# A change to a kernel

A Trainium2 kernel in Tile. Each change is traced through the code before it is run; then its result is given, and at the end why.

## The inputs

From the reference program:

~~~python
D_MODEL = 1024
BATCH = 1
SEQ = 256
DEPTH = 1
HEAD_DIM = 64
ROT_DIM = HEAD_DIM // 4
ROPE_THETA = 500000.0
QBLK = 128
DA_HEADS = 4
DA_V_DIM = 2 * HEAD_DIM
DA_QK_W = DA_HEADS * 2 * HEAD_DIM
DA_V_W = DA_HEADS * DA_V_DIM
DIL_PAIRS = ((128, 1), (512, 4), (2048, 16))
DIL_GROUPS = len(DIL_PAIRS)
DIL_HEADS = 8
DIL_W = DIL_HEADS * HEAD_DIM
IN_COLS = 2 * DA_QK_W + DA_V_W + 3 * DIL_GROUPS * DIL_W + 2 * D_MODEL
N_EXPERTS = 32
TOP_K = 4
D_FF = D_MODEL
SWIGLU_ALPHA = 1.702
SWIGLU_LIMIT = 7.0
MOE_BLK = 128
DN_ALPHA = (2 * DEPTH) ** 0.25
DN_BETA = (8 * DEPTH) ** -0.25
EPS = 1e-5
kernel_name = "hybrid_diffattn_dilated_moe_deepnorm"
_drawn_inputs = setup_inputs
def setup_inputs(seed: int = 0) -> dict:
    key = jax.random.key(seed)
    ks = jax.random.split(key, 24)
    f32 = jnp.float32
    L = DEPTH
    def nrm(k, shape, scale):
        return jax.random.normal(k, shape, f32) * scale
    return {
        "x": nrm(ks[0], (BATCH, SEQ, D_MODEL), 1.0),
        "w_in": nrm(ks[1], (L, D_MODEL, IN_COLS), D_MODEL ** -0.5),
        "b_gate": nrm(ks[2], (L, 2 * D_MODEL), 0.02),
        "lam_q1": nrm(ks[3], (L, HEAD_DIM), 0.1),
        "lam_k1": nrm(ks[4], (L, HEAD_DIM), 0.1),
        "lam_q2": nrm(ks[5], (L, HEAD_DIM), 0.1),
        "lam_k2": nrm(ks[6], (L, HEAD_DIM), 0.1),
        "subln_g": 1.0 + nrm(ks[7], (L, DA_V_DIM), 0.02),
        "w_oa": nrm(ks[8], (L, DA_V_W, D_MODEL), DA_V_W ** -0.5),
        "w_ob": nrm(ks[9], (L, DIL_W, D_MODEL), DIL_W ** -0.5),
        "w_o": nrm(ks[10], (L, D_MODEL, D_MODEL), DN_BETA * D_MODEL ** -0.5),
        "ln1_g": 1.0 + nrm(ks[11], (L, D_MODEL), 0.02),
        "ln1_b": nrm(ks[12], (L, D_MODEL), 0.02),
        "w_router": nrm(ks[13], (L, D_MODEL, N_EXPERTS), D_MODEL ** -0.5),
        "b_router": nrm(ks[14], (L, N_EXPERTS), 0.01),
        "w_gu": nrm(ks[15], (L, N_EXPERTS, D_MODEL, 2 * D_FF), D_MODEL ** -0.5),
        "b_gu": nrm(ks[16], (L, N_EXPERTS, 2 * D_FF), 0.02),
        "w_down": nrm(ks[17], (L, N_EXPERTS, D_FF, D_MODEL), DN_BETA * D_FF ** -0.5),
        "b_down": nrm(ks[18], (L, N_EXPERTS, D_MODEL), 0.02),
        "ln2_g": 1.0 + nrm(ks[19], (L, D_MODEL), 0.02),
        "ln2_b": nrm(ks[20], (L, D_MODEL), 0.02),
    }
def setup_inputs(seed=0):
    import zlib
    import numpy as np
    out = dict(_drawn_inputs(seed))
    spreads = {}
    factors = {'b_gate': 7.744,
     'lam_q1': 4.492,
     'lam_k1': 3.65,
     'lam_q2': 8.0,
     'subln_g': 5.358,
     'b_router': 4.492,
     'b_gu': 8.0,
     'b_down': 6.44,
     'ln2_g': 2.835,
     'ln2_b': 2.949}
    for name, (base, spread) in spreads.items():
        noise = np.random.default_rng([zlib.crc32(name.encode()), seed]).standard_normal(out[name].shape)
        drawn = base * np.exp(spread * noise) if base else spread * noise
        out[name] = __import__('jax').numpy.asarray(drawn.astype(out[name].dtype))
    for name, factor in factors.items():
        out[name] = (out[name] * factor).astype(out[name].dtype)
    return out
~~~

## The kernel

This version passes the check below. Parts that the changes do not touch are left out, as marked.

~~~python
from contextlib import ExitStack
import concourse.bass as bass
import concourse.tile as tile
from concourse import mybir
from concourse._compat import with_exitstack
F32 = mybir.dt.float32
F32R = mybir.dt.float32r
BF = mybir.dt.bfloat16
I32 = mybir.dt.int32
U32 = mybir.dt.uint32
AF = mybir.ActivationFunctionType
OP = mybir.AluOpType
AX = mybir.AxisListType
PSUM = bass.MemoryType.PSUM
T = 256
D = 1024
NE = 32
# ... lines 18 to 22 left out
SCHED = [(0, 1), (1, 1)]
# ... lines 24 to 63 stand in the diff
    att = ExitStack()
    mp = mix.enter_context(tc.tile_pool(name="mp", bufs=1, side="right"))
    ws = mix.enter_context(tc.tile_pool(name="ws", bufs=4, side="right"))
    ap = att.enter_context(tc.tile_pool(name="ap", bufs=1, side="left"))
# ... lines 68 to 73 stand in the diff
    csr = mp.tile([128, NE], F32, name="csr")
# ... lines 75 to 78 left out
    bc = mp.tile([128, D], F32, tag="bc", name="bgate")
    xh = mp.tile([128, 8, T], F32R, tag="ah", name="xh")
    xl = mp.tile([128, 8, T], F32R, tag="al", name="xl")
    def split(h, l, src):
        nc.scalar.copy(h, src)
        nc.vector.tensor_tensor(l, src, h.bitcast(F32), op=OP.subtract)
    for k in range(8):
        split(xh[:, k], xl[:, k], xt[:, k])
# ... lines 87 to 116 stand in the diff
        q = sc.tile([128, 2, 512], F32, tag="q", name="q", bufs=2)
        for t in range(2):
            nc.scalar.copy(q[:, t], acc[t])
        qv = q.rearrange("p t (h e) -> p t h e", e=64)
# ... lines 121 to 129 stand in the diff
            nc.gpsimd.tensor_tensor(qv[:, t, :, 0:16], ra[:, t], rb[:, t], op=OP.add)
        qT = ap.tile([128, 4, T], F32, tag="qkT", name="qT", bufs=6)
        def flip():
# ... lines 133 to 139 left out
    def proj_v(i):
        acc = proj(i)
# ... lines 142 to 149 left out
    slg = ap.tile([128, 128], F32, name="slg")
# ... lines 151 to 157 left out
    nc.vector.tensor_scalar(lsum[:, 2:3], lsum[:, 0:1], lsum[:, 1:2], LAMBDA_INIT, op0=OP.subtract, op1=OP.add)
# ... lines 159 to 169 stand in the diff
        for c in range(2):
            s = ps1.tile([128, 2, T], F32, tag="s", name="s", bufs=2)
# ... lines 172 to 179 left out
        for c in range(2):
            for t in range(2):
                i = 2 * c + t
                nc.scalar.activation(e[:, c, t], e[:, c, t], AF.Exp, bias=st[:, 4 + i:5 + i], scale=0.125,
                                     accum_out=st[:, 8 + i:9 + i])
# ... lines 185 to 194 left out
        nc.scalar.copy(aT, p)
        o = ps1.tile([128, 2, 128], F32, tag="s", name="o", bufs=2)
# ... lines 197 to 213 stand in the diff
        kg.append(proj_qk(4 + 3 * g))
        vg.append(proj_v(5 + 3 * g))
    for c in range(4):
        o = ps1.tile([128, 2, 128], F32, tag="acc", name="o", bufs=4)
        for t in range(2):
            ts = slice(t * 128, t * 128 + 128)
# ... lines 220 to 225 left out
            for j in range(2):
                e = sc.tile([128, 512], F32, tag="e", name="ed", bufs=2)
                st = sc.tile([128, 4], F32, tag="std", name="std", bufs=3)
# ... lines 229 to 237 left out
                eT.append(sc.tile([128, 4, 128], F32, tag="pT", name="eT"))
                nc.scalar.copy(eT[j], p)
            for k in range(4):
                v = (vg[0][:, 0], vg[0][:, 1], vg[1][:, t], vg[2][:, t])[k]
# ... lines 242 to 248 stand in the diff
    lncol = cp.tile([128, 2, 8], F32, name="lncol")
    nc.sync.dma_start(lncol, lnc)
    nc.sync.dma_start(brow, bcast(b_r))
    nc.gpsimd.tensor_tensor(wrg, wr, lncol[:, 0][:, :, None].to_broadcast([128, 8, NE]), op=OP.mult)
# ... lines 253 to 288 stand in the diff
        proj_gate(2 * b, bc)
        proj_gate(2 * b + 1, bc)
        acc = accs()
        w = wchunk(16 + b)
        for c in range(2):
# ... lines 294 to 305 stand in the diff
                    h = mh[:, 4 * c:4 * c + 4, t * 128:t * 128 + 128]
                    nc.scalar.activation(h, p, AF.Copy, scale=0.5)
# ... lines 308 to 312 left out
    for k in range(8):
        nc.tensor.matmul(p[:, 1], cst[:, C_ONE:C_ONE + 1].to_broadcast([128, 128]), wrg[:, k], start=k == 0,
# ... lines 315 to 341 stand in the diff
        filled[0] += 1
# ... lines 343 to 361 stand in the diff
            hl = pieces(w, [k], [c], fresh)[k, c]
# ... lines 363 to 366 left out
    tixf = cp.tile([128, 2, 4], F32)
    mkb = cp.tile([128, 2, NE], BF)
# ... lines 369 to 376 stand in the diff
        zs = x1[:, t, c * 512:c * 512 + 512]
        nc.vector.scalar_tensor_tensor(zs, zs, ALPHA, acc[t][c], op0=OP.mult, op1=OP.add)
# ... lines 379 to 398 left out
        zT = ws.tile([128, 4, 128], F32, tag="wh", name="zT") if t else zT0[:, c]
        nc.scalar.copy(zT, p)
        return zT
    def logits(lt, zT, c):
# ... lines 403 to 409 stand in the diff
        lp = ps1.tile([128, NE], F32, tag="tp", name="lp", bufs=2)
        nc.tensor.matmul(lp, lts, cst[:, C_FOLD:C_FOLD + NE], start=True, stop=True)
# ... lines 412 to 421 left out
    def ranks(t):
        if t:
            nc.tensor.matmul(pr[:, 1], ones, mkb[:, 0], start=True, stop=False)
        nc.tensor.matmul(pr[:, t], tri, mkb[:, t], start=not t, stop=True)
# ... lines 426 to 432 stand in the diff
            nc.tensor.matmul(xg0p[k // 2][:, k % 2], x1[:, t, k * 128:k * 128 + 128], oh0[:, t],
                             start=t == 0 and k % 2 == 0, stop=t == 1, skip_group_check=True)
    def first_out(i):
        for u in range(2):
# ... lines 437 to 451 stand in the diff
        for k in ks:
            three(acc[t][c], mh, ml, hls[k, c], 4 + k, t, False, k == 3)
# ... lines 454 to 477 left out
    logits(lt[1], z10, 0)
    ranks(0)
# ... lines 480 to 494 stand in the diff
    for i in range(2):
        first_rows(1, [2 * i, 2 * i + 1])
        first_out(i)
    def second_rows():
        for i in range(2, 4):
            first_rows(1, [2 * i, 2 * i + 1])
# ... lines 501 to 507 stand in the diff
        f()
        for d in waiting:
            d[0] -= 1
        due = [d for d in waiting if d[0] <= 0]
        waiting[:] = [d for d in waiting if d[0] > 0]
        for d in due:
            d[1]()
    def later(delay, f):
        waiting.append([delay, f])
# ... lines 517 to 541 stand in the diff
            for t in range(2):
                nc.tensor.transpose(p[:, t], og[:, t], ident)
# ... lines 544 to 551 stand in the diff
                for t in range(2):
                    nc.tensor.matmul(p[:, i, 0:n], x1[:, t, (k + i) * 128:(k + i) * 128 + 128], oh[:, t, 0:n],
                                     start=t == 0, stop=t == 1)
# ... lines 555 to 606 stand in the diff
                    add_to_y(ogT[:, t], dn, t, n)
# ... lines 608 to 621 stand in the diff
    def add_to_y(lhs, rhs, t, n):
        nc.tensor.matmul(y[t][n], lhs, rhs, start=(t, n) not in touched, stop=False, skip_group_check=True)
# ... lines 624 to 631 stand in the diff
    perm = cp.tile([NE, NE], F32)
    oc = cp.tile([128, 2, NE], F32)
    order = cp.tile([128, NE], I32)
    gw = cp.tile([128, 2, 4], F32)
    gs = cp.tile([128, 8], F32)
# ... lines 637 to 643 stand in the diff
    cnt = cp.tile([128, 1], F32)
# ... lines 645 to 676 left out
    def sort_d():
        p = ps1.tile([128, 4, NE], F32, tag="tp", name="prs", bufs=2)
        for j in range(4):
# ... lines 680 to 689 stand in the diff
        for c in range(2):
# ... lines 691 to 696 stand in the diff
            nc.gpsimd.tensor_scalar(ov[:, 2], ov[:, 0], 64.0 * m, None, op0=OP.is_gt)
            nc.gpsimd.tensor_tensor(ov[:, 1], ov[:, 1], ov[:, 2], op=OP.add)
        nc.gpsimd.memset(cums, 0.0)
        nc.gpsimd.tensor_copy(cums[:, 0, 1:], ov[:, 1])
        for m in range(5):
            s = 1 << m
            a, b = cums[:, m % 2], cums[:, (m + 1) % 2]
            nc.gpsimd.tensor_copy(b[:, 1:1 + s], a[:, 1:1 + s])
# ... lines 705 to 713 stand in the diff
    later(6, sort_c)
    later(8, sort_d)
# ... lines 716 to 735 stand in the diff
                later(2 + 2 * t + n, lambda t=t, n=n: (add_to_y(rgT[:, 2 + t], bdn[:, n * 512:n * 512 + 512], t, n),
                                           add_to_y(aid, x1[:, t, n * 512:n * 512 + 512], t, n)))
    stt = [cp.tile([128, 2, 6], F32, tag="bns", name="bns", bufs=2) for _ in range(2)]
    mv = [cp.tile([128, 5], F32, tag="mv", name="mv", bufs=2) for _ in range(2)]
    def last_norm(t, n):
        nc.vector.bn_stats(stt[t][:, n], y[t][n])
# ... lines 742 to 769 stand in the diff
    with tc.If(n_over > 0):
        with tc.For_i(0, n_over, 1):
            sel = wk.tile([128, 3, NE], F32, tag="og", name="sel")
            val = cp.tile([128, 8], F32, tag="val", name="val")
# ... lines 774 to 779 left out
            for i, row in enumerate([oc[:, 0], sel[:, 1], rgs[:, 0], rgs[:, 1], rgs[:, 2], rgs[:, 3]]):
                nc.vector.tensor_tensor_reduce(sel[:, 2], sel[:, 0], row, scale=1.0, scalar=0.0, op0=OP.mult,
                                               op1=OP.add, accum_out=val[:, i:i + 1])
            nc.vector.tensor_copy(ei, val[:, 0:1])
# ... lines 784 to 806 stand in the diff
            for t in range(2):
                last_norm(t, n)
# ... lines 809 to 826 left out
def _layout(inputs):
    import numpy as np
    tok = np.arange(T)
    order = np.argsort((tok % 4) * 64 + (tok // 4 % 4) * 16 + tok // 16)
# ... lines 831 to 838 left out
    a["b_gate"] = inputs["b_gate"][0]
# ... lines 840 to 870 stand in the diff
    c[:NE, C_KEYC] = key
    c[:NE, C_ECOL] = e
    c[:, C_POS:C_POS + NE] = [r for r, _ in SCHED]
    c[:, C_NH] = -0.5
# ... lines 875 to 881 stand in the diff
    m[:, :, 0:256][k <= q] = 0.0
    m[:, :, 256:512][(k <= q) & (q - k <= 128)] = 0.0
    ks = order.reshape(2, 1, 128)
    m[:, :, 512:640][(ks <= q) & ((q - ks) % 4 == 0)] = 0.0
# ... lines 886 to 893 stand in the diff
    from concourse.bass_utils import run_bass_kernel_spmd
    laid, order = _layout({k: np.asarray(v) for k, v in inputs.items()})
    nc = bacc.Bacc("TRN2", target_bir_lowering=False, num_devices=1)
    arrays, args = {}, []
    for name in _ARGS:
        a = np.ascontiguousarray(laid[name])
        arrays[f"in_{name}_dram"] = a
        args.append(nc.dram_tensor(f"in_{name}_dram", a.shape, mybir.dt.from_np(a.dtype), kind="ExternalInput").ap())
    args.append(nc.dram_tensor("out_0_dram", (2, 128, D), F32, kind="ExternalOutput").ap())
# ... lines 903 to 909 left out
~~~

## The check

Each version is built for the chip and then run in the instruction-level simulator with its race detector on. The run must end, and the outputs must be finite and agree with the reference within bounds. A version can fail by a data race, a semaphore race, a deadlock, NaN or inf, wrong values, a read of memory that it has not written, or a refusal by the build. The simulator fills memory that was never written with NaN and refuses most reads of bytes that still belong to an earlier tile. Tile gives a tile its slot at its first write; tiles of one tag take their slots in the order in which the code first writes them, while other ready work may be reordered; a deadlock over slots is found when the kernel is built.

## Change 1, to the kernel above

~~~diff
--- before.py
+++ after.py
@@ -24,40 +24,46 @@
 for _i in range(2, NE):
     SCHED.append((TWO[_i], 2) if _i in TWO else (_i + 4 - sum(p < _i for p in TWO), 1))
 NST = 2
-C_ID, C_TRI, C_IO0, C_IO1 = 0, 128, 256, 384
-C_CC, C_SS = 512, 544
-C_KEY, C_POS, C_CAP = 576, 608, 640
-C_KEYC, C_ECOL = 672, 673
-C_NH, C_IOE, C_FOLD, C_ONE = 674, 675, 707, 739
-NCONST = 740
+LATE = 20
+ORDER = [list(range(8)) + [8, 10, 9, 11], list(range(12))]
+LAST = [1] * 10 + [2, 4]
+C_ID, C_IO = 0, 128
+C_KEY, C_POS, C_CAP, C_IOE, C_FOLD = 256, 288, 320, 352, 384
+C_KEYC, C_ECOL, C_NH, C_ONE = 416, 417, 418, 419
+NCONST = 420
+C_TRI, C_CC, C_SS = 0, 128, 160
+NFIRST = 192
 @with_exitstack
-def layer(ctx: ExitStack, tc: tile.TileContext, x_tok, x_t, wmix, b_gate, lam, subln, ln, lnc, w_r, b_r,
-          wg0, wg1, wg2, wg3, wd0, wd1, b_down, consts, masks, out):
+def layer(ctx: ExitStack, tc: tile.TileContext, x_tok, x_t, wmix, b_gate, lam, subln, ln, lnc, w_r, b_r, *rest):
     nc = tc.nc
+    EW, (b_down, consts, first, masks, out) = rest[:12], rest[12:]
     def bcast(ap):
         return bass.AP(tensor=ap.tensor, offset=ap.offset, ap=[[0, 128]] + [list(a) for a in ap.ap])
     cp = ctx.enter_context(tc.tile_pool(name="cp", bufs=1, side="left"))
-    ringa = ctx.enter_context(tc.tile_pool(name="ringa", bufs=3, side="left"))
+    ringa = ctx.enter_context(tc.tile_pool(name="ringa", bufs=6, side="left"))
     xp = ctx.enter_context(tc.tile_pool(name="xp", bufs=1, side="right"))
     gp = ctx.enter_context(tc.tile_pool(name="gp", bufs=1, side="right"))
     xt = ringa.tile([128, 8, T], F32, tag="slot", name="xt")
-    w0 = ringa.tile([128, 4096], F32, tag="slot", name="w")
-    for k in range(0, 8, 2):
-        nc.sync.dma_start(xt[:, k:k + 2], x_t[:, k:k + 2])
-        nc.sync.dma_start(w0[:, k * 512:k * 512 + 1024], wmix[0, :, k * 512:k * 512 + 1024])
+    chunk0 = [ringa.tile([128, 2064], F32, tag="slot", name="w") for _ in range(2)]
+    for k0, k1 in ((0, 1), (1, 2), (2, 4), (4, 6), (6, 8)):
+        nc.sync.dma_start(xt[:, k0:k1], x_t[:, k0:k1])
+        nc.sync.dma_start(chunk0[k0 // 4][:, k0 % 4 * 512:(k0 % 4 + k1 - k0) * 512], wmix[0, :, k0 * 512:k1 * 512])
+    x1 = xp.tile([128, 2, D], F32)
+    def wchunk(i):
+        if i == 0:
+            return chunk0
+        w = [ringa.tile([128, 2064], F32, tag="slot", name="w") for _ in range(2)]
+        for h in range(2):
+            nc.sync.dma_start(w[h][:, 0:2048], wmix[i, :, h * 2048:h * 2048 + 2048])
+        return w
+    chunk1 = wchunk(1)
     cst = cp.tile([128, NCONST], F32)
     nc.sync.dma_start(cst, consts)
     ident = cst[:, C_ID:C_ID + 128]
     mhalf = cst[:, C_NH:C_NH + 1]
-    x1 = xp.tile([128, 2, D], F32)
-    def wchunk(i):
-        if i == 0:
-            return w0
-        w = ringa.tile([128, 4096], F32, tag="slot", name="w")
-        nc.sync.dma_start(w, wmix[i])
-        return w
+    lrow = cp.tile([32, 128], F32)
+    nc.sync.dma_start(lrow, ln)
     tri = cp.tile([128, 128], BF)
-    nc.vector.tensor_copy(tri, cst[:, C_TRI:C_TRI + 128])
     ones = cp.tile([128, 128], BF)
     nc.vector.memset(ones, 1.0)
     mix = ExitStack()
@@ -68,6 +74,9 @@
     sc = att.enter_context(tc.tile_pool(name="sc", bufs=2, side="left"))
     ps1s = ExitStack()
     ps1 = ps1s.enter_context(tc.tile_pool(name="ps1", bufs=1, space=PSUM))
+    cs1 = ap.tile([128, NFIRST], F32)
+    nc.sync.dma_start(cs1, first)
+    nc.vector.tensor_copy(tri, cs1[:, C_TRI:C_TRI + 128])
     msk = ap.tile([128, 2, 768], F32)
     wr = mp.tile([128, 8, NE], F32, name="wr")
     brow = mp.tile([128, NE], F32, name="brow")
@@ -87,30 +96,26 @@
     lsum = cp.tile([128, 4], F32)
     scr = sc.tile([128, 64], F32, tag="ya", name="scr")
     pending = []
-    def product(ah, al, w, kk, n, outs):
-        def go(k0, first, last):
-            wv = w.rearrange("p (k n) -> p k n", k=kk)
-            for k in range(kk):
-                if k == kk * 3 // 4:
-                    while pending:
-                        pending.pop(0)()
-                for c in range(n // 512):
-                    cs = slice(0, 512)
-                    h = ws.tile([128, 512], F32R, tag="wh", name="wh")
-                    l = ws.tile([128, 512], F32R, tag="wl", name="wl")
-                    split(h, l, wv[:, k, c * 512:c * 512 + 512])
-                    for t in range(2):
-                        ts = slice(t * 128, t * 128 + 128)
-                        st, en = first and k == 0, last and k == kk - 1
-                        o = outs[t][c]
-                        nc.tensor.matmul(o, ah[:, k0 + k, ts], h[:, cs], start=st, stop=False)
-                        nc.tensor.matmul(o, ah[:, k0 + k, ts], l[:, cs], start=False, stop=False)
-                        nc.tensor.matmul(o, al[:, k0 + k, ts], h[:, cs], start=False, stop=en)
-        return go
+    def fresh(*_):
+        h = ws.tile([128, 512], F32R, tag="wh", name="wh")
+        l = ws.tile([128, 512], F32R, tag="wl", name="wl")
+        return h, l
+    def three(o, ah, al, hl, k, t, first, last):
+        ts = slice(t * 128, t * 128 + 128)
+        nc.tensor.matmul(o, ah[:, k, ts], hl[0], start=first, stop=False)
+        nc.tensor.matmul(o, ah[:, k, ts], hl[1], start=False, stop=False)
+        nc.tensor.matmul(o, al[:, k, ts], hl[0], start=False, stop=last)
     def proj(i):
         acc = [ps1.tile([128, 512], F32, tag="acc", name="acc", bufs=4) for _ in range(2)]
-        w = wchunk(i)
-        product(xh, xl, w, 8, 512, [[a] for a in acc])(0, True, True)
+        w = chunk1 if i == 1 else wchunk(i)
+        for k in range(8):
+            if k == 6:
+                while pending:
+                    pending.pop(0)()
+            hl = fresh()
+            split(*hl, w[k // 4][:, k % 4 * 512:k % 4 * 512 + 512])
+            for t in range(2):
+                three(acc[t], xh, xl, hl, k, t, k == 0, k == 7)
         return acc
     def proj_qk(i):
         acc = proj(i)
@@ -121,9 +126,9 @@
         ra = sc.tile([128, 2, 8, 16], F32, tag="ra", name="ra", bufs=1)
         rb = sc.tile([128, 2, 8, 16], F32, tag="rb", name="rb", bufs=1)
         for t in range(2):
-            cc = cst[:, C_CC + 16 * t:C_CC + 16 * t + 16][:, None, :].to_broadcast([128, 8, 16])
-            s0 = cst[:, C_SS + 16 * t:C_SS + 16 * t + 8][:, None, :].to_broadcast([128, 8, 8])
-            s1 = cst[:, C_SS + 16 * t + 8:C_SS + 16 * t + 16][:, None, :].to_broadcast([128, 8, 8])
+            cc = cs1[:, C_CC + 16 * t:C_CC + 16 * t + 16][:, None, :].to_broadcast([128, 8, 16])
+            s0 = cs1[:, C_SS + 16 * t:C_SS + 16 * t + 8][:, None, :].to_broadcast([128, 8, 8])
+            s1 = cs1[:, C_SS + 16 * t + 8:C_SS + 16 * t + 16][:, None, :].to_broadcast([128, 8, 8])
             nc.gpsimd.tensor_tensor(ra[:, t], qv[:, t, :, 0:16], cc, op=OP.mult)
             nc.gpsimd.tensor_tensor(rb[:, t, :, 0:8], qv[:, t, :, 8:16], s0, op=OP.mult)
             nc.gpsimd.tensor_tensor(rb[:, t, :, 8:16], qv[:, t, :, 0:8], s1, op=OP.mult)
@@ -159,11 +164,8 @@
     neglam = lsum[:, 3:4]
     nc.vector.tensor_scalar(neglam, lsum[:, 2:3], -1.0, None, op0=OP.mult)
     nc.vector.tensor_scalar(slg, slg, 1.0 - LAMBDA_INIT, None, op0=OP.mult)
-    g0 = gp.tile([128, 4112], F32, tag="g0", name="g0")
-    g1 = gp.tile([128, 4112], F32, tag="g1", name="g1")
-    gates = g0[:, 0:4096].rearrange("p (t g n) -> p t g n", t=2, g=4)
-    yah, yal, ybh, ybl = [g1[:, i * 1024:i * 1024 + 1024].bitcast(F32R).rearrange("p (k n) -> p k n", k=4)
-                          for i in range(4)]
+    ya, yb = [gp.tile([128, 2, 4, T], F32R, tag=f"g{i}", name=f"y{i}") for i in range(2)]
+    gates = [gp.tile([128, 4, 512], F32, tag=f"g{i + 2}", name=f"gates{i}") for i in range(2)]
     for h in range(4):
         e = sc.tile([128, 2, 2, T], F32, tag="e", name="e", bufs=2)
         st = sc.tile([128, 16], F32, tag="st", name="st")
@@ -197,17 +199,17 @@
         for t in range(2):
             for k in range(2):
                 nc.tensor.matmul(o[:, t], aT[:, k, t], va[:, k, h * 128:h * 128 + 128], start=k == 0, stop=k == 1)
-        ya = sc.tile([128, 2, 128], F32, tag="ya", name="ya")
+        yn = sc.tile([128, 2, 128], F32, tag="ya", name="yn")
         sq = sc.tile([128, 8], F32, tag="sq", name="sq")
         for t in range(2):
-            nc.scalar.activation(ya[:, t], o[:, t], AF.Square, accum_out=sq[:, t:t + 1])
+            nc.scalar.activation(yn[:, t], o[:, t], AF.Square, accum_out=sq[:, t:t + 1])
         nc.vector.tensor_scalar(sq[:, 2:4], sq[:, 0:2], 1.0 / 128, EPS, op0=OP.mult, op1=OP.add)
         nc.gpsimd.tensor_tensor(sq[:, 4:6], sq[:, 2:4], mhalf.to_broadcast([128, 2]), op=OP.pow)
         p2 = ps1.tile([128, 2, 128], F32, tag="tp", name="tp", bufs=2)
         for t in range(2):
-            nc.vector.scalar_tensor_tensor(ya[:, t], o[:, t], sq[:, 4 + t:5 + t], slg, op0=OP.mult, op1=OP.mult)
-            nc.tensor.transpose(p2[:, t], ya[:, t], ident)
-        split(yah[:, h], yal[:, h], p2.rearrange("p a b -> p (a b)"))
+            nc.vector.scalar_tensor_tensor(yn[:, t], o[:, t], sq[:, 4 + t:5 + t], slg, op0=OP.mult, op1=OP.mult)
+            nc.tensor.transpose(p2[:, t], yn[:, t], ident)
+        split(ya[:, 0, h], ya[:, 1, h], p2.rearrange("p a b -> p (a b)"))
     qg, kg, vg = [], [], []
     for g in range(3):
         qg.append(proj_qk(3 + 3 * g))
@@ -242,7 +244,7 @@
                 for j in range(2):
                     nc.tensor.matmul(o[j * 64:j * 64 + 64, t], v[:, c * 128 + j * 64:c * 128 + j * 64 + 64], eT[j][:, k],
                                      start=k == 0, stop=k == 3)
-        split(ybh[:, c], ybl[:, c], o.rearrange("p a b -> p (a b)"))
+        split(yb[:, 0, c], yb[:, 1, c], o.rearrange("p a b -> p (a b)"))
     nc.sync.dma_start(bc, bcast(b_gate[0:D]))
     nc.sync.dma_start(x1, x_tok)
     nc.sync.dma_start(wr, w_r)
@@ -253,36 +255,25 @@
     def proj_gate(g, bc):
         acc = proj(12 + g)
         for t in range(2):
-            nc.vector.tensor_tensor(gates[:, t, g], acc[t], bc[:, (g % 2) * 512:(g % 2) * 512 + 512],
+            nc.vector.tensor_tensor(gates[t][:, g], acc[t], bc[:, (g % 2) * 512:(g % 2) * 512 + 512],
                                     op=OP.add)
-            nc.scalar.activation(gates[:, t, g], gates[:, t, g], AF.Tanh, scale=0.5)
+            nc.scalar.activation(gates[t][:, g], gates[t][:, g], AF.Tanh, scale=0.5)
     att.close()
     ringb = ExitStack()
-    ringbp = ringb.enter_context(tc.tile_pool(name="ringb", bufs=4, side="left", reuse_waits="tile"))
+    ringbp = ringb.enter_context(tc.tile_pool(name="ringb", bufs=8, side="left", reuse_waits="tile"))
     wk0 = ringb.enter_context(tc.tile_pool(name="wk0", bufs=1, side="left", reuse_waits="tile"))
     def pieces(w, ks, cs, alloc):
-        wv = w.rearrange("p (k n) -> p k n", k=4)
         out = {}
         for k in ks:
             for c in cs:
-                h, l = alloc(k, c)
-                split(h, l, wv[:, k, c * 512:c * 512 + 512])
-                out[k, c] = (h, l)
+                out[k, c] = alloc(k, c)
+                split(*out[k, c], w[k // 2][:, k % 2 * 1024 + c * 512:k % 2 * 1024 + c * 512 + 512])
         return out
-    def three(o, ah, al, hl, k, t, first, last):
-        ts = slice(t * 128, t * 128 + 128)
-        nc.tensor.matmul(o, ah[:, k, ts], hl[0], start=first, stop=False)
-        nc.tensor.matmul(o, ah[:, k, ts], hl[1], start=False, stop=False)
-        nc.tensor.matmul(o, al[:, k, ts], hl[0], start=False, stop=last)
-    def fresh(k, c):
-        h = ws.tile([128, 512], F32R, tag="wh", name="wh")
-        l = ws.tile([128, 512], F32R, tag="wl", name="wl")
-        return h, l
     def accs():
         return [[ps1.tile([128, 512], F32, tag="acc", name="acc", bufs=4) for _ in range(2)] for _ in range(2)]
     mh = mp.tile([128, 8, T], F32R, tag="ah", name="mh")
     ml = mp.tile([128, 8, T], F32R, tag="al", name="ml")
-    for b, (yh, yl) in enumerate(((yah, yal), (ybh, ybl))):
+    for b, yy in enumerate((ya, yb)):
         if b:
             bc = mp.tile([128, D], F32, tag="bc", name="bgate")
             nc.sync.dma_start(bc, bcast(b_gate[D:]))
@@ -294,12 +285,12 @@
             for k in range(4):
                 hl = pieces(w, [k], [c], fresh)[k, c]
                 for t in range(2):
-                    three(acc[t][c], yh, yl, hl, k, t, k == 0, k == 3)
-            for t in range(2):
-                g = gates[:, t, 2 * b + c]
+                    three(acc[t][c], yy[:, 0], yy[:, 1], hl, k, t, k == 0, k == 3)
+            for t in range(2):
+                g = gates[t][:, 2 * b + c]
                 nc.vector.scalar_tensor_tensor(g, g, 1.0, acc[t][c], op0=OP.add, op1=OP.mult)
                 if b == 1:
-                    nc.vector.tensor_tensor(g, g, gates[:, t, c], op=OP.add)
+                    nc.vector.tensor_tensor(g, g, gates[t][:, c], op=OP.add)
                     p = ps1.tile([128, 4, 128], F32, tag="tp", name="tp", bufs=2)
                     for k in range(4):
                         nc.tensor.transpose(p[:, k], g[:, k * 128:k * 128 + 128], ident)
@@ -315,27 +306,24 @@
                          stop=k == 7)
     nc.vector.tensor_tensor(brow, brow, p[:, 0], op=OP.add)
     nc.vector.tensor_copy(csr, p[:, 1])
-    EW = [wg0, wg1, wg2, wg3, wd0, wd1]
-    B, A, C0, C1, DD = (ringbp, "slot"), (ringa, "slot"), (gp, "g0"), (gp, "g1"), (None, "slot")
-    SLOTS = [B, B, B, B, A, C0, A, A, C1, DD]
-    ITEMS = [(j, c) for j in range(NE) for c in range(6)]
-    NORM = 6 * (NE - 4)
+    B, A, DD = (ringbp, "slot"), (ringa, "slot"), (None, "slot")
+    G = [(gp, f"g{i}") for i in range(4)]
+    SLOTS = [B] * 8 + [A, A, G[2], G[3]] + [A] * 4 + [G[0], G[1]] + [DD] * 3
+    NS = len(SLOTS)
+    ITEMS = [(j, c) for j in range(NE) for c in ORDER[j >= LATE]]
+    NORM = next(i for i in range(12 * (NE - 4), len(ITEMS)) if i % NS == SLOTS.index(G[2]))
     ITEMS.insert(NORM, "norm")
     chunks, src = {}, {}
     def slot(i, n):
-        if i > NORM + 9:
-            i = NORM + 10 + (i - NORM - 10) % 9 + 1
-        pool, tag = SLOTS[i % 10]
+        if i >= NORM + NS:
+            i = NORM + 1 + (i - NORM - NS) % (NS - 1)
+        pool, tag = SLOTS[i % NS]
         return (pool or ringd).tile([128, n], F32, tag=tag, name="w")
     def sources(j, idx):
         if j < NST:
             return [e[j] for e in EW]
         e = bass.ds(nc.sync.value_load(idx, min_val=0, max_val=NE - 1), 1)
         return [w[e].rearrange("o p f -> (o p) f") for w in EW]
-    def fetch(w, s, n, parts=1):
-        for i in range(parts):
-            sl = slice(i * n // parts, (i + 1) * n // parts)
-            nc.sync.dma_start(w[:, sl], s[:, sl])
     filled = [0]
     def fill():
         i = filled[0]
@@ -343,19 +331,22 @@
         if i >= len(ITEMS):
             return
         if ITEMS[i] == "norm":
-            norm_table(i)
+            chunks["norm"] = slot(i, 2 * D)
             return
         j, c = ITEMS[i]
         if c == 0:
             src[j] = sources(j, order[0:1, j:j + 1] if j >= NST else None)
-        n = 4112 if c == 0 else 4096
+        n = 2048 if c else 2064
         w = slot(i, n)
-        fetch(w, src[j][c], n, 4 if j == NE - 1 and c > 3 else 1)
+        parts = LAST[c] if j == NE - 1 else 1
+        for u in range(parts):
+            sl = slice(u * n // parts, (u + 1) * n // parts)
+            nc.sync.dma_start(w[:, sl], src[j][c][:, sl])
         chunks[j, c] = w
     acc = accs()
     w = wchunk(18)
     w19 = wchunk(19)
-    for _ in range(len(SLOTS) - 2):
+    for _ in range(NS - 5):
         fill()
     for k in range(4):
         for c in range(2):
@@ -369,8 +360,8 @@
     io32 = cst[:, C_IOE:C_IOE + NE]
     rg = cp.tile([128, 4, NE], F32)
     zT0 = mp.tile([128, 2, 4, 128], F32, tag="bc", name="zT0")
-    oh0 = wk0.tile([128, 2, 64 * NST], F32, name="oh0")
-    xg0 = [wk0.tile([128, 2, 64 * NST], F32, name=f"xg0{k}") for k in range(4)]
+    oh0 = wk0.tile([128, 2, 64 * NST], F32, tag="oh", name="oh0")
+    xg0 = wk0.tile([128, 8, 64 * NST], F32, tag="xg0", name="xg0")
     mvs = [(cp.tile([128, 2, 6], F32, tag="bns", name="bns", bufs=2),
             cp.tile([128, 5], F32, tag="mv", name="mv", bufs=2)) for _ in range(2)]
     def normed(t, c, st=True):
@@ -403,7 +394,7 @@
         for k in range(4):
             nc.tensor.matmul(lt[32 * k:32 * k + 32, :], wrg[:, 4 * c + k], zT[:, k], start=c == 0, stop=c == 1)
     def logits_copy(lt):
-        lts = ws.tile([128, 128], F32, tag="lts", name="lts", bufs=2)
+        lts = ws.tile([128, 128], F32, tag="lts", name="lts", bufs=1)
         nc.scalar.copy(lts, lt)
         return lts
     def logits_end(lts):
@@ -426,7 +417,7 @@
     def places(t):
         nc.vector.scalar_tensor_tensor(rg[:, t], pr[:, t], 1.0, mkb[:, t], op0=OP.add, op1=OP.mult)
         for j in range(NST):
-            nc.vector.tensor_scalar(oh0[:, t, j * 64:j * 64 + 64], cst[:, C_IO0:C_IO0 + 64], rg[:, t, j:j + 1], None,
+            nc.vector.tensor_scalar(oh0[:, t, j * 64:j * 64 + 64], cst[:, C_IO:C_IO + 64], rg[:, t, j:j + 1], None,
                                     op0=OP.is_equal)
     def first_rows(t, ks):
         for k in ks:
@@ -437,15 +428,15 @@
             k = 2 * i + u
             g, b = lncol[:, 0, k:k + 1], lncol[:, 1, k:k + 1]
             if i % 2:
-                nc.scalar.activation(xg0[i][:, u], xg0p[i][:, u], AF.Identity, bias=b, scale=g)
+                nc.scalar.activation(xg0[:, k], xg0p[i][:, u], AF.Identity, bias=b, scale=g)
             else:
-                nc.vector.tensor_scalar(xg0[i][:, u], xg0p[i][:, u], g, b, op0=OP.mult, op1=OP.add)
+                nc.vector.tensor_scalar(xg0[:, k], xg0p[i][:, u], g, b, op0=OP.mult, op1=OP.add)
     man = ExitStack()
     man.enter_context(tc.manual_schedule())
-    w3 = gp.tile([128, 4112], F32, tag="g1", name="w3")
-    w3 = w3[:, 0:4096].bitcast(F32R).rearrange("p (k u n) -> p k u n", k=4, u=2)
-    hls = pieces(w19, range(4), [0], lambda k, c: (w3[:, k, 0], w3[:, k, 1]))
+    w3 = [gp.tile([128, 2, 2, 512], F32R, tag=f"g{i}", name=f"w3{i}") for i in range(2)]
+    hls = pieces(w19, range(4), [0], lambda k, c: (w3[k // 2][:, k % 2, 0], w3[k // 2][:, k % 2, 1]))
     hls.update(pieces(w19, range(4), [1], fresh))
+    fill()
     fill()
     lt = [ps1.tile([128, 128], F32, tag="s", name="lt", bufs=2) for _ in range(2)]
     def w_o(t, c, ks):
@@ -480,15 +471,15 @@
     normed(1, 1)
     norm_end(*mvs[1])
     z11 = flip_rows(1, 1)
+    logits(lt[1], z11, 1)
+    lts1 = logits_copy(lt[1])
     places(0)
     xg0p = [ps1.tile([128, 2, 128], F32, tag="acc", name="xgp0", bufs=4) for _ in range(4)]
-    first_rows(0, range(4))
-    logits(lt[1], z11, 1)
-    lts1 = logits_copy(lt[1])
+    first_rows(0, range(2))
     norm_shift(1, mvs[1][1])
     norm_rows(1)
     lp1 = logits_end(lts1)
-    first_rows(0, range(4, 8))
+    first_rows(0, range(2, 8))
     top4(1, lp1)
     ranks(1)
     places(1)
@@ -501,7 +492,7 @@
             first_out(i)
     mix.close()
     ex = ExitStack()
-    ringd = ex.enter_context(tc.tile_pool(name="ringd", bufs=1, side="right", reuse_waits="tile"))
+    ringd = ex.enter_context(tc.tile_pool(name="ringd", bufs=3, side="right", reuse_waits="tile"))
     wk = ex.enter_context(tc.tile_pool(name="wk", bufs=1, side="right", reuse_waits="tile"))
     waiting = []
     def step(f):
@@ -517,25 +508,24 @@
     def drain():
         while waiting:
             waiting.pop(0)[1]()
-    def norm_table(i):
-        w = slot(i, 2 * D + 512)
-        chunks["norm"] = w
-        nc.sync.dma_start(w[0:4, 2 * D:], ln[1])
-    def spread(lrow, i):
+    def spread(which, i):
         p = ps1.tile([128, 512], F32, tag="tp", name="lnp", bufs=2)
-        nc.tensor.matmul(p, ident[0:4, i:i + 1].to_broadcast([4, 128]), lrow, start=True, stop=True)
+        for q in range(4):
+            r = 16 * which + 4 * i + q
+            nc.tensor.matmul(p[:, q * 128:q * 128 + 128], ident[0:32, r:r + 1].to_broadcast([32, 128]), lrow,
+                             start=True, stop=True)
         return p
     def norm_spread():
         w = chunks["norm"]
         for i in range(4):
-            later(3 + 3 * i, lambda i=i: nc.scalar.copy(w[:, i * 512:i * 512 + 512], spread(w[0:4, 2 * D:], i)))
-    def onehot(rank, io, oh):
-        for t in range(2):
-            nc.vector.tensor_scalar(oh[:, t], io[:, 0:64], rank[t], None, op0=OP.is_equal)
-    def weighted(rank, gate, io):
+            later(3 + 3 * i, lambda i=i: nc.scalar.copy(w[:, i * 512:i * 512 + 512], spread(1, i)))
+    def onehot(rank, oh):
+        for t in range(2):
+            nc.vector.tensor_scalar(oh[:, t], cst[:, C_IO:C_IO + 64], rank[t], None, op0=OP.is_equal)
+    def weighted(rank, gate):
         og = wk.tile([128, 2, 128], F32, tag="og", name="og")
         for t in range(2):
-            nc.vector.tensor_scalar(og[:, t], io, rank[t], gate[t], op0=OP.is_equal, op1=OP.mult)
+            nc.vector.tensor_scalar(og[:, t], cst[:, C_IO:C_IO + 128], rank[t], gate[t], op0=OP.is_equal, op1=OP.mult)
         ogT = wk.tile([128, 2, 128], F32, tag="ogT", name="ogT", bufs=2)
         def flip():
             p = ps1.tile([128, 2, 128], F32, tag="tp", name="ogp", bufs=2)
@@ -544,8 +534,10 @@
             nc.scalar.copy(ogT, p)
         later(2, flip)
         return ogT
+    xgs = [(wk0, "xg0"), (wk, "xg")]
     def gather(oh, n):
-        xg = wk.tile([128, 8, 128], F32, tag="xg", name="xg", bufs=2)
+        xgs.append(xgs.pop(0))
+        xg = xgs[-1][0].tile([128, 8, 128], F32, tag=xgs[-1][1], name="xg")
         def half(k):
             p = ps1.tile([128, 4, 128], F32, tag="tp", name="xgp", bufs=2)
             for i in range(4):
@@ -555,52 +547,52 @@
             nc.vector.tensor_copy(xg[:, k:k + 4, 0:n], p[:, :, 0:n])
         later(1, lambda: half(0))
         later(2, lambda: half(4))
-        return lambda k: xg[:, k]
-    def bias_of(ws_):
+        return xg
+    def bias_of(w):
         bias = cp.tile([128, 16], F32, tag="bgu", name="bgu", bufs=3)
-        nc.gpsimd.tensor_copy(bias, ws_[0][:, 4096:4112])
+        nc.gpsimd.tensor_copy(bias, w[:, 2048:2064])
         return bias
-    def expert_in(ws_, xg, b, n, act, done, between=None):
+    def expert_in(ws_, xg, b, n, done, between=None):
         g = ps1.tile([128, 512], F32, tag="s", name="gu", bufs=2)
         def pair(k):
-            w = ws_[2 * n + k // 4][:, (k % 4) * 1024:(k % 4) * 1024 + 1024]
             for u in range(2):
-                nc.tensor.matmul(g[u * 64:u * 64 + 64, :], xg(k)[:, b * 64:b * 64 + 64], w[:, u * 512:u * 512 + 512],
+                o = k % 2 * 1024 + u * 512
+                nc.tensor.matmul(g[u * 64:u * 64 + 64, :], xg[:, k, b * 64:b * 64 + 64], ws_(4 * n + k // 2)[:, o:o + 512],
                                  start=k == 0, stop=k == 7)
         for k in range(8):
             step(lambda: pair(k))
-            if done and k % 4 == 3:
+            if done and k % 2:
                 done()
             if between and k == 3:
                 between()
         return g
-    def expert_in_end(bias, g, n, act):
+    def expert_in_end(bias, g, n, act, delay):
         bias = bias[:, 8 * n:8 * n + 8].rearrange("p (c u) -> p c u", u=2)
-        gt = wk.tile([128, 512], F32, tag="gt", name="gt", bufs=3)
+        gt = wk.tile([128, 512], F32, tag="gt", name="gt", bufs=2)
         nc.scalar.copy(gt, g)
         def flip():
             p = ps1.tile([128, 4, 2, 64], F32, tag="tp", name="gup", bufs=2)
             for c in range(4):
                 nc.tensor.transpose(p[:, c].rearrange("p u s -> p (u s)"), gt[:, c * 128:c * 128 + 128], ident)
             h = wk.tile([128, 4, 2, 64], F32, tag="h", name="h")
+            a = act[:, 4 * n:4 * n + 4]
             nc.vector.tensor_tensor(h, p, bias[:, :, :, None].to_broadcast([128, 4, 2, 64]), op=OP.add)
             nc.vector.tensor_scalar(h[:, :, 0], h[:, :, 0], 7.0, None, op0=OP.min)
-            sg = wk.tile([128, 4, 64], F32, tag="sg", name="sg")
-            nc.scalar.activation(sg, h[:, :, 0], AF.Sigmoid, scale=1.702)
+            nc.scalar.activation(a, h[:, :, 0], AF.Sigmoid, scale=1.702)
             nc.vector.tensor_scalar(h[:, :, 1], h[:, :, 1], 7.0, -7.0, op0=OP.min, op1=OP.max)
-            nc.vector.tensor_tensor(sg, sg, h[:, :, 0], op=OP.mult)
-            nc.vector.scalar_tensor_tensor(act[:, 4 * n:4 * n + 4], h[:, :, 1], 1.0, sg, op0=OP.add, op1=OP.mult)
-        later(2, flip)
-    MIXED = [(0, (0, 2)), (1, (0, 2)), (0, (4, 6)), (1, (4, 6))]
-    HALVES = [(0, (0, 2, 4, 6)), (1, (0, 2, 4, 6))]
-    def expert_out(ws_, act, ogT, done, order, ended=None):
+            nc.vector.tensor_tensor(a, a, h[:, :, 0], op=OP.mult)
+            nc.vector.scalar_tensor_tensor(a, h[:, :, 1], 1.0, a, op0=OP.add, op1=OP.mult)
+        later(delay, flip)
+    def expert_out(ws_, act, ogT, done, late, ended=None):
         d = [None, None]
-        def pair(n, k):
+        def pair(c, k):
+            n = c // 2 - 4
             for u in range(2):
-                nc.tensor.matmul(d[n][u * 64:u * 64 + 64, :], act[:, k + u], ws_[4 + n][:, (k + u) * 512:(k + u) * 512 + 512],
+                o = (k % 4 + u) * 512
+                nc.tensor.matmul(d[n][u * 64:u * 64 + 64, :], act[:, k + u], ws_(c)[:, o:o + 512],
                                  start=k == 0, stop=k == 6)
         def back(n):
-            dn = wk.tile([128, 512], F32, tag="gt", name="ds_", bufs=3)
+            dn = wk.tile([128, 512], F32, tag="gt", name="ds_", bufs=2)
             nc.scalar.copy(dn, d[n])
             def add():
                 for t in range(2):
@@ -608,14 +600,15 @@
                     if ended:
                         ended(t, n)
             later(2, add)
-        for n, ks in order:
-            if d[n] is None:
+        for c in ORDER[late][8:]:
+            n, h = divmod(c - 8, 2)
+            if h == 0:
                 d[n] = ps1.tile([128, 512], F32, tag="s", name="dn", bufs=2)
-            for k in ks:
-                step(lambda: pair(n, k))
-            if ks[-1] == 6:
-                if done:
-                    done()
+            for k in (4 * h, 4 * h + 2):
+                step(lambda: pair(c, k))
+            if done:
+                done()
+            if h:
                 back(n)
     y = [[ps1.tile([128, 512], F32, tag="acc", name="y", bufs=4) for _ in range(2)] for _ in range(2)]
     touched = set()
@@ -624,8 +617,12 @@
         touched.add((t, n))
     def cols(a, k, j):
         return [a[:, k + t, j:j + 1] for t in range(2)]
-    def io(b):
-        return cst[:, C_IO0 + 128 * b:C_IO0 + 128 * b + 128]
+    def rank(j, b):
+        if b == 0:
+            return cols(rgs, 0, j)
+        r = cp.tile([128, 2], F32, tag="rk", name="rk", bufs=4)
+        nc.vector.tensor_scalar(r, rgs[:, 0:2, j], 64.0 * b, None, op0=OP.subtract)
+        return [r[:, t:t + 1] for t in range(2)]
     key = cp.tile([128, NE], F32)
     col = cp.tile([NE, 4], F32)
     cmp = cp.tile([NE, NE], F32)
@@ -637,7 +634,6 @@
     rgT = cp.tile([NE, 4, 128], F32)
     rgs = cp.tile([128, 4, NE], F32)
     cap = cst[:, C_CAP:C_CAP + NE]
-    ov = cp.tile([128, 4, NE], F32)
     cums = cp.tile([128, 2, 1 + NE], F32)
     cum = cums[:, 1]
     nov = cp.tile([128, 1], I32)
@@ -680,10 +676,8 @@
             nc.tensor.matmul(p[:, j], rgT[:, j], perm, start=True, stop=True)
         nc.vector.tensor_copy(rgs, p)
     def scale_rows():
-        lrow = wk.tile([4, 512], F32, tag="gt", name="lrow", bufs=3)
-        nc.sync.dma_start(lrow, ln[0])
         def part(c, i):
-            p = spread(lrow, 2 * i + c)
+            p = spread(0, 2 * i + c)
             for t in range(2):
                 z = x1[:, t, c * 512:c * 512 + 512]
                 nc.vector.tensor_tensor(z, z, p, op=(OP.mult, OP.add)[i])
@@ -691,6 +685,7 @@
             for i in range(2):
                 later(9 + 4 * c + 2 * i, lambda c=c, i=i: part(c, i))
     def overflow():
+        ov = wk.tile([128, 4, NE], F32, tag="h", name="ov")
         nc.gpsimd.tensor_tensor(ov[:, 0], oc[:, 1], cap, op=OP.subtract)
         nc.gpsimd.tensor_scalar(ov[:, 1], ov[:, 0], 0.0, None, op0=OP.is_gt)
         for m in range(1, 4):
@@ -705,9 +700,10 @@
             nc.gpsimd.tensor_tensor(b[:, 1 + s:], a[:, 1 + s:], a[:, 1:1 + NE - s], op=OP.add)
         nc.gpsimd.tensor_copy(nov, cum[:, NE:NE + 1])
         nc.gpsimd.memset(cnt, 0.0)
-    bdn = wk.tile([NE, D], F32, tag="xg", name="bdn", bufs=2)
+    bdn = wk.tile([NE, D], F32, tag="xg", name="bdn")
     nc.sync.dma_start(bdn, b_down)
-    fill()
+    for _ in range(3):
+        fill()
     later(1, sort_a)
     later(1, gates_of_four)
     later(4, sort_b)
@@ -716,20 +712,20 @@
     scale_rows()
     later(8, overflow)
     blocks = [(j, b) for j, (_, nb) in enumerate(SCHED) for b in range(nb)]
-    place = {(j, 0): (lambda k: xg0[k // 2][:, k % 2], j) for j in range(NST)}
+    place = {(j, 0): (xg0, j) for j in range(NST)}
     def prepare(j):
         for b in range(SCHED[j][1]):
             if (j, b) not in place:
                 i = blocks.index((j, b))
                 two = blocks[i:i + 2]
-                oh = wk.tile([128, 2, 128], F32, tag="oh", name="oh")
-                for i, (jj, bb) in enumerate(two):
-                    onehot(cols(rgs, 0, jj), io(bb), oh[:, :, i * 64:i * 64 + 64])
+                oh = wk0.tile([128, 2, 128], F32, tag="oh", name="oh")
+                for i, jb in enumerate(two):
+                    onehot(rank(*jb), oh[:, :, i * 64:i * 64 + 64])
                 xg = gather(oh, 64 * len(two))
                 for i, jb in enumerate(two):
                     place[jb] = (xg, i)
     def residual():
-        aid = wk.tile([128, 128], F32, tag="oh", name="aid")
+        aid = wk0.tile([128, 128], F32, tag="oh", name="aid")
         nc.vector.tensor_scalar(aid, ident, ALPHA, None, op0=OP.mult)
         for t in range(2):
             for n in range(2):
@@ -742,28 +738,27 @@
         if n == 1:
             norm_end(stt[t], mv[t])
     for j, (_, nb) in enumerate(SCHED):
-        w6 = [chunks.get((j, c)) for c in range(6)]
+        late = j >= LATE
+        def of_j(c):
+            return chunks[j, c]
         acts = [wk.tile([128, 8, 64], F32, tag="act", name="act", bufs=2) for _ in range(nb)]
         ogTs = []
-        bias = bias_of(w6)
-        if j == NE - 4:
+        bias = bias_of(chunks[j, 0])
+        if j == NE - 3:
             norm_spread()
         for n in range(2):
             for b in range(nb):
-                xg, i = place[j, b]
-                w6 = [chunks.get((j, c)) for c in range(6)]
-                expert_in_end(bias, expert_in(w6, xg, i, n, acts[b], fill if b == nb - 1 else None,
-                                              second_rows if j + n == 0 else None), n, acts[b])
+                done = fill if b == nb - 1 else None
+                g = expert_in(of_j, *place[j, b], n, done, second_rows if j + n == 0 else None)
+                expert_in_end(bias, g, n, acts[b], 1 if late else 2)
                 if n == 0:
-                    ogTs.append(weighted(cols(rgs, 0, j), cols(rgs, 2, j), io(b)))
+                    ogTs.append(weighted(rank(j, b), cols(rgs, 2, j)))
             if n == 0 and j == 1:
                 residual()
             if n == 1 and j + 1 < NE:
                 prepare(j + 1)
         for b in range(nb):
-            w6 = [chunks.get((j, c)) for c in range(6)]
-            expert_out(w6, acts[b], ogTs[b], fill if b == nb - 1 else None, HALVES if j > 20 else MIXED,
-                       last_norm if j == NE - 1 else None)
+            expert_out(of_j, acts[b], ogTs[b], fill if b == nb - 1 else None, late, last_norm if j == NE - 1 else None)
     drain()
     lnt = chunks["norm"]
     n_over = nc.values_load(nov[0:1, 0:1], min_val=0, max_val=48)
@@ -784,23 +779,22 @@
             for t in range(2):
                 nc.vector.tensor_scalar(val[:, 2 + t:3 + t], val[:, 2 + t:3 + t], val[:, 1:2], None, op0=OP.subtract)
             sr = sources(NE, ei[0:1, 0:1])
-            w6 = []
-            for c in range(6):
-                n = 4112 if c == 0 else 4096
-                w = slot((0, 1, 2, 3, 4, 6)[c], n)
-                fetch(w, sr[c], n)
-                w6.append(w)
-            oh = wk.tile([128, 2, 128], F32, tag="oh", name="oh")
-            rank = [val[:, 2 + t:3 + t] for t in range(2)]
-            onehot(rank, io(0), oh[:, :, 0:64])
-            ogT = weighted(rank, [val[:, 4 + t:5 + t] for t in range(2)], io(0))
+            w12 = []
+            for c in range(12):
+                n = 2048 if c else 2064
+                w12.append(slot((8, 9, 11, 12, 13, 14, 15, 16, 17, 18, 19, 20)[c], n))
+                nc.sync.dma_start(w12[c], sr[c])
+            oh = wk0.tile([128, 2, 128], F32, tag="oh", name="oh")
+            rk = [val[:, 2 + t:3 + t] for t in range(2)]
+            onehot(rk, oh[:, :, 0:64])
+            ogT = weighted(rk, [val[:, 4 + t:5 + t] for t in range(2)])
             xg = gather(oh, 64)
             drain()
             act = wk.tile([128, 8, 64], F32, tag="act", name="act", bufs=2)
-            bias = bias_of(w6)
+            bias = bias_of(w12[0])
             for n in range(2):
-                expert_in_end(bias, expert_in(w6, xg, 0, n, act, None), n, act)
-            expert_out(w6, act, ogT, None, HALVES)
+                expert_in_end(bias, expert_in(w12.__getitem__, xg, 0, n, None), n, act, 1)
+            expert_out(w12.__getitem__, act, ogT, None, False)
             drain()
             nc.vector.tensor_scalar(cnt, cnt, 1.0, None, op0=OP.add)
         for n in range(2):
@@ -840,31 +834,32 @@
     a["lam"] = np.concatenate([inputs[n][0] for n in ("lam_q1", "lam_k1", "lam_q2", "lam_k2")])
     a["subln"] = inputs["subln_g"][0]
     a["ln"] = np.stack([np.concatenate([inputs[f"ln{i}_g"][0], inputs[f"ln{i}_b"][0]]) for i in (1, 2)])
-    a["ln"] = a["ln"].reshape(2, 4, 512)
+    a["ln"] = a["ln"].reshape(32, 128)
     a["lnc"] = np.stack([inputs["ln1_g"][0].reshape(8, 128).T, inputs["ln1_b"][0].reshape(8, 128).T], axis=1)
     a["w_r"] = inputs["w_router"][0].reshape(8, 128, NE).transpose(1, 0, 2)
     a["b_r"] = inputs["b_router"][0]
-    gu = inputs["w_gu"][0].reshape(NE, 2, 4, 128, 2, 2, 512).transpose(0, 5, 1, 3, 2, 4, 6).reshape(NE, 4, 128, 4096)
+    gu = inputs["w_gu"][0].reshape(NE, 4, 2, 128, 2, 2, 512).transpose(0, 5, 1, 3, 2, 4, 6).reshape(NE, 8, 128, 2048)
     bias = inputs["b_gu"][0].reshape(NE, 2, 8, 128).transpose(0, 3, 2, 1).reshape(NE, 128, 16)
     a["wg0"] = np.concatenate([gu[:, 0], bias], axis=2)
-    for c in range(1, 4):
+    for c in range(1, 8):
         a[f"wg{c}"] = gu[:, c]
-    dn = inputs["w_down"][0].reshape(NE, 8, 128, 2, 512).transpose(3, 0, 2, 1, 4).reshape(2, NE, 128, 4096)
-    a["wd0"], a["wd1"] = dn[0], dn[1]
+    dn = inputs["w_down"][0].reshape(NE, 2, 4, 128, 2, 512).transpose(4, 1, 0, 3, 2, 5).reshape(4, NE, 128, 2048)
+    for c in range(4):
+        a[f"wd{c}"] = dn[c]
     a["b_down"] = inputs["b_down"][0]
     c = np.zeros((128, NCONST), np.float32)
+    f = np.zeros((128, NFIRST), np.float32)
     p = np.arange(128)
     c[:, C_ID:C_ID + 128] = np.eye(128)
-    c[:, C_TRI:C_TRI + 128] = p[:, None] < p[None, :]
-    c[:, C_IO0:C_IO0 + 128] = p % 64 + 1
-    c[:, C_IO1:C_IO1 + 128] = p % 64 + 65
+    c[:, C_IO:C_IO + 128] = p % 64 + 1
+    f[:, C_TRI:C_TRI + 128] = p[:, None] < p[None, :]
     c[:, C_IOE:C_IOE + NE] = p[:NE]
     freq = np.float32(500000.0) ** (-np.arange(0, 16, 2, dtype=np.float32) / np.float32(16))
     ang = order.astype(np.float32)[:, None] * freq.astype(np.float32)[None, :]
     cos, sin = np.cos(ang).reshape(2, 128, 8), np.sin(ang).reshape(2, 128, 8)
     for t in range(2):
-        c[:, C_CC + 16 * t:C_CC + 16 * t + 16] = np.concatenate([cos[t], cos[t]], axis=1)
-        c[:, C_SS + 16 * t:C_SS + 16 * t + 16] = np.concatenate([-sin[t], sin[t]], axis=1)
+        f[:, C_CC + 16 * t:C_CC + 16 * t + 16] = np.concatenate([cos[t], cos[t]], axis=1)
+        f[:, C_SS + 16 * t:C_SS + 16 * t + 16] = np.concatenate([-sin[t], sin[t]], axis=1)
     e = np.arange(NE)
     key = (31 - e) + np.where(e < NST, 65536.0 * (NST - e), 0.0)
     c[:, C_KEY:C_KEY + NE] = key
@@ -875,7 +870,7 @@
     c[:, C_ONE] = 1.0
     c[:, C_FOLD:C_FOLD + NE] = p[:, None] % NE == p[None, :NE]
     c[:, C_CAP:C_CAP + NE] = [64 * n for _, n in SCHED]
-    a["consts"] = c
+    a["consts"], a["first"] = c, f
     m = np.full((2, 128, 768), NEG, np.float32)
     q = order.reshape(2, 128, 1)
     k = order.reshape(1, 1, T)
@@ -886,8 +881,8 @@
     m[:, :, 640:768][(ks <= q) & ((q - ks) % 16 == 0)] = 0.0
     a["masks"] = m.transpose(1, 0, 2)
     return a, order
-_ARGS = ["x_tok", "x_t", "wmix", "b_gate", "lam", "subln", "ln", "lnc", "w_r", "b_r", "wg0", "wg1", "wg2", "wg3", "wd0",
-         "wd1", "b_down", "consts", "masks"]
+_ARGS = ["x_tok", "x_t", "wmix", "b_gate", "lam", "subln", "ln", "lnc", "w_r", "b_r"] + [
+    f"wg{c}" for c in range(8)] + [f"wd{c}" for c in range(4)] + ["b_down", "consts", "first", "masks"]
 def kernel(**inputs):
     import numpy as np
     import concourse.bacc as bacc
~~~

### Trace

1. Inventory, in diff order.
- Constants: `cst` goes from 740 to 420 columns, a 192-column `cs1` appears, and LATE, ORDER and LAST are added.
- `ringa` goes from 3 to 6 bufs with 2064-wide tiles. `chunk0`/`chunk1` are pairs, and `lrow` [32,128] sits in `cp`.
- `tri` is copied from `cs1`. `product` is folded into `proj`, `fresh` and `three`, and rope reads `cs1`.
- `g0`/`g1` become four tags: `ya`, `yb` and two `gates`. `ya` in `sc` becomes `yn`.
- `ringb` goes from 4 to 8 bufs, `pieces` takes half chunks, and SLOTS grows to 21 with a new NORM and `slot`.
- `fill` prefetches 16, then 2, then 3. `oh0`/`xg0` get tags in `wk0`, and `lts` bufs goes 2 to 1.
- `w3` is split, `logits` moves before `places(0)`, and `ringd` has 3 bufs.
- `spread` uses 32 rows, `rank` subtracts 64, and `gather` alternates pools.
- `gt` bufs goes 3 to 2, `sg` is dropped in favour of `act`, and `ov` moves into tag `h`.
- The overflow loop takes 12 chunks, and the host layouts follow.

2. Constants. C_IO covers 128..255, then KEY 256, POS 288, CAP 320, IOE 352, FOLD 384..415, and single columns 416..419. These are disjoint and fill 420. In `first`, TRI is 0..127, CC 128..159 and SS 160..191, and the host writes all of them into `f`. `nc.sync.dma_start(cs1, first)` precedes the `tri` copy.

3. First chunks. The pairs (0,1),(1,2),(2,4) fill `chunk0[0]` columns 0..2047. (4,6),(6,8) fill `chunk0[1]`. `proj` reads `w[k // 4][:, k % 4 * 512...]`: k=0 is columns 0..511, k=5 is half 1 columns 512..1023, k=7 is 1536..2047. All are written. Tag order is xt, w, w, then chunk1's two, so five of six slots. Chunk 2 takes the sixth and one that comes free: xt's once xt is split, or `chunk0[0]`'s once its columns are split.

4. `ya[:, 0, h]` is [128,256] and matches `p2`. `yy[:, 0]` is [128,4,T], indexed `[:, k, ts]` with k up to 3. `h.bitcast(F32)` still applies to an F32R slice. Mix weights (k n) with n=1024: k=3, c=1 gives half 1 at 1536..2047, correct.

5. Prefetch before the manual section: 16 fills. Items 0..7 use ringb. Items 8,9 use the two A slots of chunk 17, item 10 uses g2 and 11 uses g3 (gates already combined), 12,13 take w18's slots and 14,15 take w19's. Does a load wait on something queued behind it on sync? For items 12 to 15 the releases are the split reads on ACT and DVE, whose weights were requested earlier by `wchunk(18)`, `wchunk(19)`. Then `w3` takes g0 and g1 after ya/yb are finished, and items 16,17 follow it there. Their release is the `w_o` matmuls, which need no later DMA. No cycle appears in printed lines. Lines 454 to 477 are left out.

6. Ring arithmetic. Each expert frees 12 chunks: eight odd-k calls and four in `expert_out`. After 21 fills, item i is requested once chunk i-21 is consumed. Item 21 goes to ringb slot 0 after `pair(1)`, when chunk (0,0) and its bias have been read. Middle item 100 uses slot 16, last held by item 79, which is consumed. Consumption order for j<20 is 8,10,9,11 by `ORDER[late][8:]`, the same list as ITEMS. For j>=20 both are ascending.

7. NORM: 12*28 = 336 = 16*21, so the first i with i%21 = 10 is 346. Items 347..366 reuse positions 326..345, whose chunks are consumed. Item 367 maps to 347 + 0, whose chunk index is 346, exactly the newest consumed. Item 384 maps to 364, which is chunk 363 = 384-21. No mapped position has residue 10, so g2 stays with the norm tile.

8. The norm tile now has no DMA; its first write is ACT's copy from j=29. By then 348 chunks are consumed, so fill 346 has run and chunk 325 is done. The four copies cover 2048 columns before `drain()`. `lnt` is read after that.

9. `spread`: row 16*which + 4*i + q of a (32,128) reshape is column block i*512+q*128 of the gain/bias row. `scale_rows` uses i' = 2*i + c, matching gain then bias. Lhs is [32,128] and rhs [32,128], both at partition 0. Four `start=True` matmuls share a bank. Each clears bits, not data, and none accumulates afterwards, so the Trainium skill's PSUM page rule about `first_mm` leaves earlier columns readable.

10. Item 24 is (2,0), and its `value_load` reads `order`. It is the fourth fill of expert 0, after step 8, where earlier it came at step 12. `sort_c` runs after step 6 and `sort_d` at step 8, inside `step` before `done()`. If `order` were written by something postponed further, the load would read unwritten memory. The body is left out. The printed delays put every sort stage before the load.

11. Expert weights. gu (NE,4,2,128,2,2,512) transposed gives index n*4 + k//2 with column k%2*1024+u*512, as `pair` reads. Down: (n, h) maps to c-8 = 2n+h. `n = c // 2 - 4` gives 0,0,1,1, and k%4+u covers 0..3. Bias sits at 2048..2063 of the 2064-wide chunk 0.

12. `act` as scratch: `a` is written by ACT, multiplied, then finished in place. Is act[4] ready? Early, `flip` lands after step 2 and c=9 starts at step 5. Late, delay 1 lands after step 1 and c=9 starts at step 3. Program order is right for both.

13. `gt` with two buffers. In expert_out the n=1 tile is transposed after step 2. dn0 is made after step 6 (late: 4) and used two steps on. dn1 is made after step 8 and used at the next expert's step 2. The next gt is made at its step 8. No moment has three live.

14. `gather` rotates first and then takes `xgs[-1]`, so the first gather writes wk0's xg0. That happens in `prepare(2)`, after expert 1's n=1 reads of xg0. The second uses wk `xg`, where `bdn` was read at steps 2..5 of expert 1's second half. `aid` in tag oh follows oh0 (last read in expert 0) and precedes the first `oh`. With two-block experts each `prepare` issues at most one gather, so only the buffer two gathers old is overwritten.

15. `rank` minus 64 compared with 1..64 equals the former compare with 65..128, and unrouted 0 becomes -64. `ov` is written and read within the printed `overflow` at step 8, before the first `h` at step 10. Oc and cap are both available there.

16. `lts` with one buffer: `ranks(0)` needs mkb from the first tile's logits, so lts 0 is folded before `lts1`. `places(0)` precedes `first_rows(0, range(2))`.

17. Space, final phase: ringa +192, ringb +256, gp +128, ringd +8320. wk loses gt 2048, xg 4096, oh 1024 and sg 1024, which is 8192. cp changes by -1280 +512 -512 plus about 128 for rk. The net is below the earlier figure. The attention phase adds cs1's 768 but saves 512 in ws and about 1150 in cp.

18. Overflow loop: positions 8,9,12..15 are six A tiles, 11,16,17 are g3,g0,g1, and 18..20 are ringd's three. Twelve tiles, none of them g2.

19. Weighing: no printed line leads to a fault. The riskiest new access is the earlier `order` read for item 24, closed as far as printed by `later(4, sort_b)`. Next is the reuse at item 367, closed by `NORM + 1 + (i - NORM - NS) % (NS - 1)`. The forecast is a pass, with residual doubt about unseen sort lines and slots in the manual section.

Verdict before the run: it passes the check (chance of passing: 84 in 100).

### Result

The version passed the check.

## Why change 1 passed

A near version deadlocked:

~~~text
DeadlockException: Deadlock detected!
Tile w_8150 (needed by I-8107, BassTileConditionalBlock from kernel.py::765) is waiting for a slot of tag 'g2' of pool 'gp' (bufs=1); all of that tag's slots are held by w_7416.
If the tiles on a line above must be live at the same time, raise bufs= for their tag or give some of them another tag.
  line 898, in kernel: with tile.TileContext(nc) as tc:
~~~

From that version to this one:

~~~diff
--- before.py
+++ after.py
@@ -783,5 +783,5 @@
             for c in range(12):
                 n = 2048 if c else 2064
-                w12.append(slot(8 + c, n))
+                w12.append(slot((8, 9, 11, 12, 13, 14, 15, 16, 17, 18, 19, 20)[c], n))
                 nc.sync.dma_start(w12[c], sr[c])
             oh = wk0.tile([128, 2, 128], F32, tag="oh", name="oh")
~~~

The version most easily breaks in the overflow loop, which takes twelve weight tiles while the norm table still holds one slot. In `SLOTS = [B] * 8 + [A, A, G[2], G[3]] + [A] * 4 + [G[0], G[1]] + [DD] * 3`, position 10 is `G[2]`, tag `g2` with one buffer. `NORM` is picked by `i % NS == SLOTS.index(G[2])`, which gives 346, so `chunks["norm"]` lives in `g2`. `lnt = chunks["norm"]` is taken before the loop; its reads stand in left-out lines, by its role in the last norm after the loop, and until they are done the slot cannot be released.

The near version asked for `slot(8 + c, n)`. At c = 2 that is position 10, and the build stopped: a tile needed by the conditional block waits for `g2` of `gp` (bufs=1), held by `w_7416`. The message does not say what `w_7416` is; the norm table is the likely holder, as the only live tile the code keeps there. The passing list `(8, 9, 11, 12, ...)` skips 10 and ends at 20: six `ringa` slots, g3, g0, g1 and three `ringd` slots, twelve tiles in twelve distinct slots.

The deciding rule, that a tile waits while all of its tag's slots are held by live tiles, comes from the message; the slot map comes from the code.

On a chip. No chip run of this version is shown, and a pass in the simulator leaves that open.

The trace in hindsight. Step 18 decided it: the six `ringa` positions, g3, g0, g1 and three of `ringd`, "none of them g2", with steps 7 and 8 showing that the norm tile keeps g2 and is read later. Step 18 did not spell out that position 10 would deadlock, and step 19 ranked the `order` read and item 367 above this place. No step that the verdict rests on proved false. One figure in step 17 is wrong: `gp` does not grow by 128 bytes. Among the printed tiles only `g1` ever gets 2064 columns (item 373 maps to 353, position 17) and the other three tags get 2048, so `gp` goes from 32896 to 32832 bytes per partition, 64 fewer; the step's conclusion that the net falls still holds. The recount agrees on NORM = 346, 367 mapping to 347, and 384 to 364. Steps 5, 10 and 16 rest partly on left-out lines: the `w_o` and `logits` calls and the sort bodies. The pass settles for the checker the doubt about the early `order` read and about slots in the manual section.

To carry over. When a change renumbers a slot table, list by hand every position that a late loop requests and check that none has the single-buffer tag of a tile read after the loop.
